# A change to a kernel

A Trainium2 kernel in raw Bass. Each change is traced through the code before it is run; then its result is given, and at the end why.

## The inputs

From the reference program:

~~~python
D_MODEL = 2048
BATCH = 1
SEQ = 256
DEPTH = 1
CHUNK = 64
CONV_WIDTH = D_MODEL
CONV_K = 3
SSM_WIDTH = D_MODEL // 2
SSM_GROUP = 16
SSM_GROUPS = SSM_WIDTH // SSM_GROUP
SSM_STATE = 64
DT_MIN = 0.001
DT_MAX = 0.1
RMS_EPS = 1e-6
_SIZES = (CONV_WIDTH, CONV_WIDTH, CONV_WIDTH, CONV_WIDTH,
          SSM_WIDTH, SSM_WIDTH,
          D_MODEL, D_MODEL)
N_IN = int(sum(_SIZES))
SPLITS = tuple(int(s) for s in np.cumsum(_SIZES)[:-1])
HEAD_DIM = 64
ATTN_WIDTH = D_MODEL // 2
RWKV_WIDTH = D_MODEL - ATTN_WIDTH
N_ATTN_HEADS = ATTN_WIDTH // HEAD_DIM
N_RWKV_HEADS = RWKV_WIDTH // HEAD_DIM
DILATED_PATTERNS = ((128, 1), (512, 4), (2048, 16))
REL_BUCKETS = 32
REL_MAX_DIST = 2048
RWKV_DECAY_RANK = max(32, int(round(1.8 * RWKV_WIDTH ** 0.5 / 32)) * 32)
RWKV_A_RANK = max(32, int(round(1.8 * RWKV_WIDTH ** 0.5 / 32)) * 32)
RWKV_GATE_RANK = max(32, int(round(0.6 * RWKV_WIDTH ** 0.8 / 32)) * 32)
IN_COLS = 3 * ATTN_WIDTH + RWKV_COLS
GN_EPS = 64e-5
def setup_inputs(seed=0):
    out = dict(first_inputs(seed))
    for name, value in second_inputs(seed + 1).items():
        if name != "x":
            out[name + "_2"] = value
    return out
def setup_inputs(seed=0):
    import zlib
    import numpy as np
    out = dict(_drawn_inputs(seed))
    spreads = {}
    factors = {'norm_g': 4.303,
     'a_re': 64.0,
     'a_im': 64.0,
     'log_dt': 64.0,
     'b_re': 64.0,
     'b_im': 64.0,
     'c_re': 64.0,
     'c_im': 64.0,
     'b_glu': 64.0,
     'rwkv_w_up_2': 2.884,
     'rwkv_a0_2': 3.196,
     'rwkv_k_k_2': 28.604,
     'rwkv_ln_w_2': 2.88,
     'rwkv_ln_b_2': 7.432}
    for name, (base, spread) in spreads.items():
        noise = np.random.default_rng([zlib.crc32(name.encode()), seed]).standard_normal(out[name].shape)
        drawn = base * np.exp(spread * noise) if base else spread * noise
        out[name] = __import__('jax').numpy.asarray(drawn.astype(out[name].dtype))
    for name, factor in factors.items():
        out[name] = (out[name] * factor).astype(out[name].dtype)
    return out
~~~

## The kernel

This version passes the check below. Parts that the changes do not touch are left out, as marked.

~~~python
import math
from contextlib import ExitStack
import numpy as np
import concourse.bass as bass
from concourse import mybir
F32 = mybir.dt.float32
F32R = mybir.dt.float32r
BF16 = mybir.dt.bfloat16
ALU = mybir.AluOpType
ACT = mybir.ActivationFunctionType
AX = mybir.AxisListType
P = 128
# ... lines 13 to 24 left out
CH = 64
# ... lines 26 to 58 left out
CCOLS = {}
# ... lines 60 to 65 left out
NCONST = _c
# ... lines 67 to 77 left out
class Links:
    def __init__(self, eng, sem):
        self.eng, self.sem, self.base, self.k, self.per, self.i = eng, sem, 0, 0, 0, None
# ... lines 81 to 87 left out
    def loop(self, i, per, start=0):
        self.turned = self.base + self.k
        self.base, self.k, self.i, self.per = self.turned - per * start, 0, i, per
    def done(self, turns):
        assert self.k == self.per, f"the loop's body has {self.k} links"
        self.base, self.k, self.i = self.turned + self.per * turns, 0, None
def hybrid_kernel(nc, wmain, wdown, bst_dram, cst_dram, par_dram, const_dram, x_dram, lora_dram,
                  gup_dram, bias_dram, out_dram):
    ctx = ExitStack()
    with ctx:
        base = -(-nc.sbuf_base // 64) * 64
        ctx.enter_context(nc.sbuf_tensor("arena", [P, nc.sbuf_usable_end // 4 - base // 4 - 32], F32))
        K = 1024
        def at(name, offset, shape, dtype=F32):
            return nc.alloc_sbuf_tensor_at(name, [P, *shape], dtype, offset=base + offset)
        def sem(name):
            return ctx.enter_context(nc.semaphore(name))
# ... lines 105 to 109 left out
        const = at("const", 66 * K, [NCONST])
# ... lines 111 to 156 left out
        sv = {n: wk("s_" + n, 48 + i / 8, [STATE_TILES]) for i, n in enumerate(
            ["dt", "theta", "kk", "t0", "t1", "t2", "abs", "sin", "cos", "er", "den", "lr", "li",
# ... lines 159 to 172 left out
        ba, br = abr[:, 0, :, :], abr[:, 1, :, :]
# ... lines 174 to 178 left out
        bkc = wk("bk_chunk", 32, [8, 2, CH])
        ga, *grs = (wk(n, o, [2, 8, CH]) for n, o in (("g_a", 88), ("g_r_even", 36), ("g_r_odd", 92)))
        st = wk("stack", 48, [8, 2, CH])
        bkt = wk("bk_tokens", 52, [8, P])
        mat = {n: wk("m_" + n, o, [8, CH]) for n, o in [
            ("n", 96), ("f", 98), ("nt", 40), ("w", 42), ("n2", 44), ("n2t", 46), ("n4", 56),
            ("n4t", 58), ("md", 60)]}
        xv = at("x_chunk", small + 6 * K, [8, CH])
        state = wk("state", 62, [8, CH])
        gsb = [at("out_gate_a", small + 2 * K, [4, L]), wk("out_gate_b", 72, [4, L])]
        gsq, grt = wk("gn_square", 76, [8, CH]), wk("gn_root", 78, [8, CH])
        vt = wk("v_tok", 100, [2, P])
# ... lines 191 to 198 left out
        main = ctx.enter_context(nc.psum_tensor("ps_main", [P, 4, 512], F32))
        aux = ctx.enter_context(nc.psum_tensor("ps_aux", [P, 4, 512], F32))
# ... lines 201 to 205 left out
        def cst(name):
            c, w = CCOLS[name]
            return const[:, c:c + w]
# ... lines 209 to 231 left out
            sem("ya_ready"), sem("gelu_ready"), sem("yb_ready"), sem("glu_out"), sem("yo_ready"), sem("m_ready"))
        res_ready, sq_ready = sem("res_ready"), sem("sq_ready")
        out_stored = sem("out_stored")
        norm_sum, norm_root, ms_ready = sem("norm_sum"), sem("norm_root"), sem("ms_ready")
        lora_loaded, gup_loaded = sem("lora_loaded"), sem("gup_loaded")
        lo_shifted, lo_act, up_mm, up_act = sem("lo_shifted"), sem("lo_act"), sem("up_mm"), sem("up_act")
        affine_par, act_log, rkv_out, kk_ready, kk_clamped, kk_root, kk_unit = (
            sem(n) for n in ("affine_par", "act_log", "rkv_out", "kk_ready", "kk_clamped", "kk_root", "kk_unit"))
        affine_ready, decay_sum, decay_excl, decay_exp, rk_ready, bonus_ready, head_mm = (
            sem(n) for n in ("affine_ready", "decay_sum", "decay_excl", "decay_exp", "rk_ready", "bonus_ready", "head_mm"))
        staged, core_mm, core_act, core_dve = sem("staged"), sem("core_mm"), sem("core_act"), sem("core_dve")
        core_pre, core_start = sem("core_pre"), sem("core_start")
        gn_mm, gn_mean, gn_sq, gn_var, gn_log, gn_root, gn_done = (
            sem(n) for n in ("gn_mm", "gn_mean", "gn_sq", "gn_var", "gn_log", "gn_root", "gn_done"))
        gu_mm, gate_sb, gr_taken, gate_mixed, rwh_ready = (
            sem(n) for n in ("gu_mm", "gate_sb", "gr_taken", "gate_mixed", "rwh_ready"))
        bias_loaded = [sem("bias_loaded0"), sem("bias_loaded1")]
        bias_ready, sc_mm, vt_mm, vt_sb, e_ready, max_ready, p_ready, pn_ready, pt_mm, pt_sb, o_mm, att_ready = (
            sem(n) for n in ("bias_ready", "sc_mm", "vt_mm", "vt_sb", "e_ready", "max_ready", "p_ready",
                             "pn_ready", "pt_mm", "pt_sb", "o_mm", "att_ready"))
        rwkv_ready, act_ready = sem("rwkv_ready"), sem("act_ready")
# ... lines 253 to 257 left out
        def hrow(h):
            return slice(64 * h, 64 * h + 64)
        GO = 1
        SCAN_BU, SCAN_IN, SCAN_Y = 0, (0, 1, 4, 5), 9
        KINDS = ("za", "v", "cg", "bg", "ga") * 2
        def conv_bank(p):
            return p - p // 5
        def bu_at(t):
            return aux[:, (0, 1, 3, 2)[t], :].rearrange("p (a n) -> p a n", a=2)
# ... lines 267 to 282 stand in the diff
            return banks[hrow(h), j // 4, (L + j * CH) % 512:(L + j * CH) % 512 + CH]
        PART = (4, 4, 4, 2, 2)
        def steps(names, left_out, name, last):
            order = list(names)
            k, n = order.index(name), 1
            while last and k - n >= 0 and order[k - n] in left_out:
                n += 1
# ... lines 290 to 292 left out
        def _(sp):
# ... lines 294 to 315 left out
            for c, (j0, j1) in enumerate(OUT_PIECES):
# ... lines 317 to 320 left out
        def _(pool):
            link = Links(pool, pool_link)
            pool.sem_inc(h_ready, GO)
# ... lines 324 to 330 left out
            def scan_out(i, t):
# ... lines 332 to 334 left out
                pool.wait_ge(h_ready, i * TPB + t + GO)
                nc.gpsimd.tensor_tensor(o1, gs[t % 2][:, :, :], cb, ALU.mult)
                link(nc.gpsimd.tensor_tensor(o2, gs[t % 2][:, :, :], sb_, ALU.mult))
                if t == 0:
                    pool.wait_ge(h_used, i * TPB + GO)
# ... lines 340 to 342 left out
            def scan_block(i, last=False):
                scan_out(i, 0)
                scan_out(i, 1)
                if not last:
                    pool.wait_ge(h_ready, i * TPB + 2 + GO)
                scan_out(i, 2)
                scan_out(i, 3)
                if not last:
                    pool.wait_ge(bu_ready, i * TPB + TPB)
                    scan_b(i + 1)
                    pool.wait_ge(h_used, i * TPB + TPB + GO)
                    scan_c(i + 1)
            def c_part(part, a, b):
# ... lines 356 to 359 left out
                dst = cp[:, :, :, part, :].rearrange("p a b c -> p (a b) c")
                nc.gpsimd.tensor_tensor(dst, cw[:, 0, :, :], cw[:, 1, :, :], ALU.subtract).then_inc(c_prime, 1)
                pool.wait_ge(c_prime, part + 1)
            pool.wait_ge(ssq_ready, 1)
            pool.dma_start(const[:, :], const_dram).then_inc(const_loaded, 16)
# ... lines 365 to 374 left out
            link.done(SB - 1)
# ... lines 376 to 396 left out
            with pool.Fori(1, PAIRS // 2) as i:
                for s in range(2):
                    pool.wait_ge(e_ready, i * 4 + (2 * s - 2 + GO))
# ... lines 400 to 402 left out
        def _(act):
            def split_hi(n, width=U):
# ... lines 405 to 408 left out
                nc.scalar.activation(whi[:, s, 0:width], raw[:, s, 0:width], ACT.Copy).then_inc(hi_ready, 1)
# ... lines 410 to 412 left out
            for counted in (pt_sb, ga_copied):
                act.sem_inc(counted, GO)
# ... lines 415 to 436 left out
            def normal_hi(k):
                j0, j1 = PIECES[k]
                act.wait_ge(xn_ready, k + 1)
                nc.scalar.activation(xh[:, j0:j1, :], x0[:, j0:j1, :], ACT.Copy).then_inc(xhi_ready, 1)
# ... lines 441 to 449 left out
            for b in range(8):
# ... lines 451 to 455 left out
                if b == 3:
                    act.wait_ge(ssq_ready, 1)
                    nc.scalar.activation(tmp[:, 0, :], aux[:, 3, 0:L], ACT.Sqrt, bias=eps0, scale=1.0 / D).then_inc(root_ready, 1)
# ... lines 459 to 464 left out
                drain(ACT.Copy, uraw[:, b, :], bank(At(g0 + b)), At(g0 + b))
# ... lines 466 to 495 left out
            def trig(i):
                act.wait_ge(frac_ready, i + 1)
                act.wait_ge(h_ready, i * TPB + GO)
# ... lines 499 to 503 left out
            def conv(i, i0, last=False):
                for p, kind in enumerate(KINDS):
# ... lines 506 to 521 left out
                    elif kind == "v":
                        finished(n + 1)
                        act.wait_ge(bank_free[(g.c - 3) % 4], At(g.c - 3, 8, i).turns(4, 1))
                        drain(ACT.Copy, vbuf, bank(g), g)
# ... lines 526 to 543 left out
            for b in range(16):
                split_hi(At(n0 + 2 * b + 3))
                split_hi(At(n0 + 2 * b + 4))
                if b == 0:
                    act.wait_ge(y_used, SB + GO)
# ... lines 549 to 555 left out
            for b in range(16):
                split_hi(At(n0 + 2 * b + 3))
                split_hi(At(n0 + 2 * b + 4))
                if b in (2, 4, 6, 8):
# ... lines 560 to 562 left out
                    nc.scalar.activation(ybh[:, j:j + 2, :], ug[:, j:j + 2, :], ACT.Copy).then_inc(ybh_ready, 1)
# ... lines 564 to 572 left out
            for b in range(16):
                split_hi(At(n0 + b + 3))
                act.wait_ge(f_ready, b + 1)
                nc.scalar.activation(mh[:, b, :], f[:, b % 2, :], ACT.Copy).then_inc(mh_ready, 1)
# ... lines 577 to 586 left out
            def root(src, dst, scale, eps="eps"):
                nc.scalar.activation(dst, src, ACT.Sqrt, bias=cst(eps), scale=scale).then_inc(norm_root, 1)
# ... lines 589 to 604 left out
            for b in range(24):
                split_hi(At(n0 + 2 * b + 3))
                split_hi(At(n0 + 2 * b + 4))
                if b < 8:
                    act.wait_ge(up_mm, b + 1)
                    nc.scalar.activation(sw[:, b, :], aux[:, b % 2, 0:L], ACT.Sigmoid, bias=par_c("w0", b))
                    nc.scalar.activation(aa[:, b, :], aux[:, 2 + b % 2, 0:L], ACT.Sigmoid, bias=par_c("a0", b))\
                        .then_inc(up_act, 1)
                if 1 <= b <= 8:
                    j = b - 1
                    act.wait_ge(rkv_out, j + 1)
                    nc.scalar.activation(bb[:, j, :], kr[:, j, :], ACT.Copy, scale=par_c("k_k", j))
                    nc.scalar.activation(rs[:, j, :], kr[:, j, :], ACT.Square, scale=par_c("k_k", j)).then_inc(kk_ready, 1)
                if b in (9, 10):
                    act.wait_ge(up_act, 8)
                    act.wait_ge(affine_par, 1)
                    for j in range(4 * b - 36, 4 * b - 32):
                        ins = nc.scalar.activation(ba[:, j, :], aa[:, j, :], ACT.Identity, bias=gg[:, j:j + 1],
# ... lines 623 to 637 left out
                if b in (17, 18):
                    act.wait_ge(kk_unit, 1)
                    act.wait_ge(rkv_out, 16)
                    for j in range(4 * b - 68, 4 * b - 64):
                        ins = nc.scalar.activation(rs[:, j, :], rr[:, j, :], ACT.Copy, scale=par_c("r_k", j))
                    ins.then_inc(rk_ready, 1)
            def aux_all(lo_, hi_):
                return aux[:, lo_:hi_, :].rearrange("p b n -> p (b n)").rearrange("p (j n) -> p j n", n=L)
            def exps(p):
                for h in range(2):
                    act.wait_ge(max_ready, 2 * p + h + 1)
                    for q, w in enumerate((slice(0, P), slice(P, 384))):
# ... lines 650 to 652 left out
            def values(p):
                act.wait_ge(vt_mm, p + 1 + GO)
                if p:
                    act.wait_ge(o_mm, p)
                nc.scalar.activation(vt[:, :, :].rearrange("p b n -> p (b n)"), aux[:, 2 + p % 2, L:2 * L], ACT.Copy)\
                    .then_inc(vt_sb, 1)
            def probs(p):
# ... lines 660 to 662 left out
                for h in range(2):
                    ins = nc.scalar.activation(pt[:, h, :], aux[:, h, 0:384], ACT.Copy)
# ... lines 665 to 680 left out
            def wout_hi():
                split_hi(At(n0 + first[0] + 3))
                first[0] += 1
            def out_gate(c):
                act.wait_ge(gu_mm, 4 * (c // 2) + 4)
                half = gsb[c // 2]
                nc.scalar.activation(half[:, 2 * (c % 2):2 * (c % 2) + 2, :].rearrange("p j n -> p (j n)"),
                                     main[:, c % 2, :], ACT.Copy).then_inc(gate_sb, 1)
            def gate_weight():
                act.wait_ge(gate_mixed, 1)
                for j in range(8):
                    g = gsb[j // 4][:, j % 4, :]
                    nc.scalar.activation(g, g, ACT.Copy, scale=par_c("ln_w", j))
            def toks(i):
                return slice(i * CH, (i + 1) * CH)
            def square(i):
                act.wait_ge(gn_mean, i + 1)
                nc.scalar.activation(gsq[:, :, :], vr[:, :, toks(i)], ACT.Square).then_inc(gn_sq, 1)
            def variance(i):
                act.wait_ge(gn_mm, 2 * i + 2)
                nc.scalar.activation(grt[:, :, :].rearrange("p j n -> p (j n)"), aux[:, 2, :], ACT.Copy).then_inc(gn_var, 1)
            def group_root(i, src):
                nc.scalar.activation(grt[:, :, :].rearrange("p j n -> p (j n)"), src, ACT.Ln, bias=cst("gneps"),
                                     scale=1.0 / 64).then_inc(gn_log, 1)
                act.wait_ge(gn_log, i + 1)
                nc.scalar.activation(grt[:, :, :], grt[:, :, :], ACT.Exp, scale=-0.5).then_inc(gn_root, 1)
            def rwkv_high(i, t):
                act.wait_ge(gn_done, i + 1)
                nc.scalar.activation(rwh[:, :, t], vr[:, :, t], ACT.Copy).then_inc(rwh_ready, 1)
            out_gate(0)
            out_gate(1)
            probs(PAIRS - 1)
            out_gate(2)
            out_gate(3)
            def core(i, last):
                def copy(name, dst):
# ... lines 717 to 760 stand in the diff
            square(NCH - 1)
            nc.scalar.activation(gg[:, 0:1], cst("eps"), ACT.Ln)
            act.wait_ge(gn_mm, 2 * NCH)
            group_root(NCH - 1, aux[:, 2, :])
            wout_hi()
            rwkv_high(3, toks(3))
            assert first[0] == KB
            n0 = UNIT0["woutb"]
            def x3_high(j):
                g = At(BLOCK0["woutb"] + j)
                act.wait_ge(bank_free[g.c % 4], g.turns(4, 1))
                nc.scalar.activation(x3h[:, j, :], x[:, j, :], ACT.Copy, scale=par_c("norm2", j)).then_inc(x3h_ready, 1)
# ... lines 773 to 779 left out
            def ffn(i):
                for b in range(4):
                    split_hi(At(n0 + 2 * b + 3, 8, i))
                    split_hi(At(n0 + 2 * b + 4, 8, i))
                    if b == 0 and i is None:
                        act.wait_ge(norm_sum, 2)
                        root(aux[:, 3, 0:L], tmp[:, 0, :], 1.0 / D)
# ... lines 787 to 792 left out
            def down(i, c=0, last=False):
                for b in range(4):
# ... lines 795 to 801 left out
                    ins = nc.scalar.activation(xj, xj, ACT.Copy, scale=par_c("final2", j))
# ... lines 803 to 808 left out
            root(aux[:, 3, 0:L], tmp[:, 0, :], 1.0 / D)
        @block.vector
        def _(dve):
            V = nc.vector
            link = Links(dve, dve_link)
            for counted in (bu_used, y_used, e_ready, att_ready):
                dve.sem_inc(counted, GO)
# ... lines 816 to 821 left out
            def bank(g):
                return main[:, g.c % 4, 0:L]
# ... lines 824 to 914 left out
                    link(V.scalar_tensor_tensor(s["t1"], s["kk"], -PI_B, s["t0"], ALU.mult, ALU.add))
# ... lines 916 to 922 left out
                    link(V.tensor_tensor(s["t1"], rho[:, :], s["sin"], ALU.mult))
# ... lines 924 to 945 left out
            def scan_in(i, t):
# ... lines 947 to 954 left out
                dve.wait_ge(bu_used, i * TPB + (t + 1) + GO)
                dve.wait_ge(h_ready, i * TPB + max(t - 1, 0) + GO)
# ... lines 957 to 968 left out
            def conv(i, i0=0, last=False):
                for p, kind in enumerate(KINDS):
# ... lines 971 to 974 left out
                    if p == SCAN_Y:
                        dve.wait_ge(h_used, k * TPB + TPB + GO)
# ... lines 977 to 1073 left out
            for b in range(3):
# ... lines 1075 to 1090 left out
                dst = lo[:, :] if b == 0 else f[:, b - 1, :]
# ... lines 1092 to 1146 left out
            def stage(i):
                t = tokens(i)
                for h in range(2):
                    V.tensor_copy(bkc[hrow(h), :, h, :], bb[hrow(h), :, t])
                    ins = V.tensor_copy(bkc[hrow(h), :, 1 - h, :], kr[hrow(h), :, t])
                ins.then_inc(staged, 1)
            def tokens(i):
                return slice(i * CH, (i + 1) * CH) if isinstance(i, int) else bass.ds(i * CH, CH)
            def scores(p):
# ... lines 1156 to 1158 left out
                for h in range(2):
# ... lines 1160 to 1163 left out
                    dve.wait_ge(e_ready, 2 * p + h + 1 + GO)
# ... lines 1165 to 1180 left out
            for b in range(24):
                step(At(n0), b)
                s, c = divmod(b, 3)
                if c == 0 and s >= 2:
                    dve.wait_ge(vt_mm, s - 1 + GO)
                    dve.wait_ge(sc_mm, s - 1)
                V.tensor_tensor(qkv[:, 3 * (s % 2) + c, :], main[:, b % 2, 0:L], rstd[:, :], ALU.mult).then_inc(qk_free[b % 2], 1)
# ... lines 1188 to 1200 left out
            def mask(name, h):
                c, w = CCOLS[name]
                if h is None:
                    return const[:, c:c + w].unsqueeze(1).to_broadcast([P, 8, w])
                return const[hrow(h), c:c + w].unsqueeze(1).to_broadcast([64, 8, w])
            def flat(t):
                return t[:, :, :].rearrange("p j n -> p (j n)")
            def by_head(banks):
                return heads(banks).rearrange("p (j n) -> p j n", n=CH)
            def masked_products(h, banks, r):
                cm, _ = CCOLS["maskg"]
                both = banks.rearrange("p b (j n) -> p (b j) n", n=P)
                m = const[:, cm:cm + P].unsqueeze(1).to_broadcast([P, 8, P])
                V.tensor_tensor(ga[:, h, :, :], both[:, :, 0:CH], m[:, :, 0:CH], ALU.mult)
                return V.tensor_tensor(r[:, h, :, :], both[:, :, CH:P], m[:, :, CH:P], ALU.mult)
            def diagonal_t():
                for h in range(2):
                    ins = V.tensor_tensor(mat["nt"][hrow(h), :, :], ga[hrow(h), h, :, :], mask("mdiagt", h), ALU.mult)
                return ins
            def diagonal(banks):
                return V.tensor_tensor(mat["n"][:, :, :], by_head(banks), mask("mdiag", None), ALU.mult)
            def rest(banks):
                return V.tensor_tensor(mat["f"][:, :, :], by_head(banks), mask("moff", None), ALU.mult)
            cm, _ = CCOLS["eye64"]
            eye = const[:, cm:cm + CH].unsqueeze(1).to_broadcast([P, 8, CH])
            stage(0)
# ... lines 1227 to 1230 left out
            masked_products(0, main[:, 0:2, :], grs[0]).then_inc(gr_taken, 1)
            dve.wait_ge(core_pre, 2)
            link(masked_products(1, main[:, 2:4, :], grs[0]))
            outputs(PAIRS - 1)
            link(V.memset(state[:, :, :], 0.0))
            dve.wait_ge(core_pre, 3)
            diagonal(A)
            rest(A)
            link(diagonal_t())
            V.tensor_tensor(mat["w"][:, :, :], mat["nt"][:, :, :], eye, ALU.add).then_inc(core_start, 1)
            def gate_bonus(c):
                dve.wait_ge(gate_sb, 2 * c + 2)
# ... lines 1243 to 1247 left out
            def centre(i):
                dve.wait_ge(gn_mm, 2 * i + 1)
                t = vr[:, :, tokens(i)]
                V.scalar_tensor_tensor(t, aux[:, 3, :].rearrange("p (j n) -> p j n", n=CH), -1.0 / 64, t, ALU.mult, ALU.add)\
                    .then_inc(gn_mean, 1)
            def group_out(i):
                dve.wait_ge(gn_root, i + 1)
                t = vr[:, :, tokens(i)]
                link(V.tensor_tensor(t, t, grt[:, :, :], ALU.mult))
                for c in range(2):
                    half = vr[:, 4 * c:4 * c + 4, tokens(i)]
                    ins = V.tensor_tensor(half, half, gsb[c][:, :, tokens(i)], ALU.mult)
                link(ins)
                V.tensor_tensor(t, t, sw[:, :, tokens(i)], ALU.add).then_inc(gn_done, 1)
            def rwkv_low(n, t):
                dve.wait_ge(rwh_ready, n)
                return V.tensor_tensor(rwl[:, :, t], vr[:, :, t], rwh[:, :, t].bitcast(F32), ALU.subtract)
            n0 = UNIT0["wouta"]
            taken, added = [0], [0]
            def wout_lo():
                split_lo(At(n0 + taken[0] + 3))
                taken[0] += 1
            def wout_add():
                j = added[0]
                link(V.scalar_tensor_tensor(x[:, j, :], x[:, j, :], par_c("final_g", j), rstd2[:, :], ALU.mult, ALU.mult))
                dve.wait_ge(unit_used, n0 + j + 1)
                V.tensor_tensor(x[:, j, :], x[:, j, :], main[:, j % 2, 0:L], ALU.add).then_inc(wa_free[j % 2], 1)
                added[0] += 1
            def chunk(i, last=False):
                def mm(name):
                    dve.wait_ge(core_mm, i * len(MM) + MM[name] + GO)
                def done(name, ins):
                    ins.then_inc(core_dve, steps(DV, DV_NEXT, name, last))
                    dve.wait_ge(core_dve, i * len(DV) + DV[name])
                def take(name, dst):
                    mm(name)
                    done(name, V.tensor_copy(flat(dst), heads(OUT[name])))
                def plus(name, dst, old):
                    mm(name)
# ... lines 1287 to 1347 stand in the diff
            wout_lo()
            wout_add()
            group_out(NCH - 1)
            wout_lo()
            rwkv_low(3, tokens(3)).then_inc(rwkv_ready, 1)
            wout_add()
            wout_add()
# ... lines 1355 to 1398 left out
            link.done(FB // 2 - 1)
# ... lines 1400 to 1429 left out
        def _(pe):
            for counted in (h_used, vt_mm, core_mm):
                pe.sem_inc(counted, GO)
            def unit(n, out, xs_, kb0, kbs, first, last, split=None):
# ... lines 1434 to 1436 left out
                for kk in range(kbs):
                    w = slice(kk * P, (kk + 1) * P)
# ... lines 1439 to 1484 left out
            def scan_bu(i):
                pe.wait_ge(b_loaded, i * 16 + 16)
                pe.wait_ge(u_staged, i + 1)
                pe.wait_ge(bu_used, i * TPB + GO)
                pe.wait_ge(y_used, i + GO)
# ... lines 1490 to 1496 left out
            def scan_y(i):
                pe.wait_ge(c_staged, i + 1)
                pe.wait_ge(bu_used, i * TPB + TPB + GO)
                pe.wait_ge(h_ready, i * TPB + TPB + GO)
# ... lines 1501 to 1508 left out
            with pe.Fori(0, SB) as i:
                for p, kind in enumerate(KINDS):
# ... lines 1511 to 1515 left out
                    if kind == "cg":
                        pe.wait_ge(ga_copied, i * 2 + p // 5 + GO)
# ... lines 1518 to 1525 left out
            with pe.Fori(0, 4) as i:
                for b in range(4):
                    if b == 2:
                        pe.wait_ge(ga_copied, KB + GO)
# ... lines 1530 to 1561 left out
            for j in range(8):
# ... lines 1563 to 1568 left out
                cols = slice(j * P, (j + 1) * P)
                nc.tensor.matmul(aux[:, j % 2, 0:L], lora[0:64, cols], lo[0:64, :], start=True, stop=True)
                nc.tensor.matmul(aux[:, 2 + j % 2, 0:L], lora[64:128, cols], lo[64:128, :], start=True, stop=True)\
                    .then_inc(up_mm, 1)
            def over_heads(src):
                for c0, c1 in ((0, 1), (2, 3), (1, 0), (3, 2)):
                    for h, c in ((0, c0), (1, c1)):
                        ins = nc.tensor.matmul(aux[hrow(h), c, :], cst("hones")[hrow(h), hrow(h)],
                                               src[hrow(h), 2 * c:2 * c + 2, :].rearrange("p j n -> p (j n)"),
# ... lines 1578 to 1595 left out
            def pair_scores(p):
# ... lines 1597 to 1600 left out
                pe.wait_ge(e_ready, 2 * p + GO)
                for h in range(2):
                    out = main[:, 2 + h, :]
                    nc.tensor.matmul(out[:, 0:P], q[hrow(h), 0:P], k[hrow(h), 0:P], start=True, stop=True)
                    ins = nc.tensor.matmul(out[:, P:384], q[hrow(h), P:L], k[hrow(h), :], start=True, stop=True)
                ins.then_inc(sc_mm, 1)
            def pair_values(p):
                pe.wait_ge(qk_free[3 * p % 2], (3 * p + 2) // 2 + 1)
                if p >= 2:
                    pe.wait_ge(att_ready, p - 1 + GO)
                for b in range(2):
                    ins = nc.tensor.transpose(aux[:, 2 + p % 2, L + b * P:L + (b + 1) * P],
                                              qkv[:, 3 * (p % 2) + 2, b * P:(b + 1) * P], cst("ident"))
                ins.then_inc(vt_mm, 1)
            def pair_probs(p):
                pe.wait_ge(pn_ready, 2 * p + 2)
                pe.wait_ge(pt_sb, p + GO)
                for h in range(2):
                    for b in range(3):
                        ins = nc.tensor.transpose(aux[:, h, b * P:(b + 1) * P], eb[:, h, b * P:(b + 1) * P], cst("ident"))
                ins.then_inc(pt_mm, 1)
            def pair_output(p):
                pe.wait_ge(pt_sb, p + 1 + GO)
                pe.wait_ge(vt_sb, p + 1)
                for h in range(2):
                    out = aux[hrow(h), 2 + p % 2, 0:L]
                    nc.tensor.matmul(out, vt[:, 0, hrow(h)], pt[:, h, 0:L], start=True, stop=False)
                    ins = nc.tensor.matmul(out[:, P:L], vt[:, 1, hrow(h)], pt[:, h, L:384], start=False, stop=True)
# ... lines 1629 to 1632 left out
            for b in range(24):
# ... lines 1634 to 1636 left out
                whole(At(n0 + 2 * b), main[:, b % 2, 0:L], ns)
# ... lines 1638 to 1648 left out
            cm, _ = CCOLS["eye64"]
            def toks(i):
                return slice(i * CH, (i + 1) * CH)
            PAIRED = [(h, (k + 4 * h) % 8) for k in range(8) for h in range(2)]
            def every_head(banks, fn):
                for h, j in PAIRED:
                    ins = nc.tensor.matmul(head(banks, j, h), *fn(j, h), start=True, stop=True)
                return ins
            def by_halves(banks, fn):
                for b in range(2):
                    for h in range(2):
                        c = b ^ h
                        nc.tensor.matmul(banks[hrow(h), c, L * (1 - c):L * (2 - c)], zero_b[hrow(h), :], mask_b[hrow(h), 0:L],
# ... lines 1662 to 1667 stand in the diff
                        ins = nc.tensor.matmul(head(banks, j, h), *fn(j, h), start=False, stop=(j % 4 == 3))
                return ins
            def with_a_and_r(i, h, banks):
                for j in range(8):
                    ins = nc.tensor.matmul(banks[:, j // 4, (j % 4) * P:(j % 4 + 1) * P],
                                           bkc[hrow(h), j, :, :].rearrange("p a n -> p (a n)"),
                                           abr[hrow(h), :, j, toks(i)], start=True, stop=True)
                return ins
            def a_with_b(i, banks):
                return every_head(banks, lambda j, h: (ba[hrow(h), j, toks(i)], bkc[hrow(h), j, h, :]))
            def gate_block(j):
                cols = slice(j * P, (j + 1) * P)
                out = main[:, j // 2 % 2, (j % 2) * L:(j % 2 + 1) * L]
# ... lines 1681 to 1684 left out
            def sum_heads(src, out):
                nc.tensor.matmul(out.rearrange("p (j n) -> p j n", n=CH), cst("hones"), src, start=True, stop=True)\
                    .then_inc(gn_mm, 1)
# ... lines 1688 to 1697 left out
            pe.wait_ge(gate_sb, 2)
            with_a_and_r(0, 0, main[:, 0:2, :]).then_inc(core_pre, 1)
            with_a_and_r(0, 1, main[:, 2:4, :]).then_inc(core_pre, 1)
            pair_output(PAIRS - 1)
            a_with_b(0, A).then_inc(core_pre, 1)
# ... lines 1703 to 1705 left out
            pe.wait_ge(att_ready, PAIRS + GO)
            n0 = UNIT0["wouta"]
            blocks = [0]
            def wout(count):
                for _ in range(count):
                    j, k = divmod(blocks[0], 8)
                    s, out, w = (n0 + j) % RING, main[:, j % 2, 0:L], slice(k * P, k * P + P)
                    if k == 0:
                        pe.wait_ge(lo_ready, n0 + j + 1)
                        if j >= 2:
                            pe.wait_ge(wa_free[j % 2], j // 2)
                    nc.tensor.matmul(out, whi[:, s, w], atth[:, k, :], start=(k == 0), stop=False)
                    nc.tensor.matmul(out, whi[:, s, w], attl[:, k, :], start=False, stop=False)
                    ins = nc.tensor.matmul(out, wlo[:, s, w], atth[:, k, :], start=False, stop=(k == 7))
                    if k == 7:
                        ins.then_inc(unit_used, 1)
                    blocks[0] += 1
            for i in range(NCH):
                last = i == NCH - 1
                def dv(name, back=0):
                    pe.wait_ge(core_dve, (i - back) * len(DV) + DV[name])
                def ac(name, back=0):
                    pe.wait_ge(core_act, (i - back) * len(AC) + AC[name])
                def done(name, ins):
# ... lines 1730 to 1743 stand in the diff
                for h, j in PAIRED:
# ... lines 1745 to 1833 stand in the diff
            wout(6)
            pe.wait_ge(gn_sq, NCH)
            sum_heads(gsq[:, :, :], aux[:, 2, :])
            wout(10)
            assert blocks[0] == 8 * KB
            pe.wait_ge(rwkv_ready, 1)
            n0, g0 = UNIT0["woutb"], BLOCK0["woutb"]
# ... lines 1841 to 1866 left out
            nc.tensor.matmul(aux[:, 3, 0:L], cst("ones"), acc[:, 0, :], start=True, stop=False)
            pe.wait_ge(sq_ready, 3 * KB)
            nc.tensor.matmul(aux[:, 3, 0:L], cst("ones"), sq[:, 0, :], start=False, stop=True).then_inc(norm_sum, 1)
# ... lines 1870 to 1876 left out
def _stream(w_in, w_out_a, w_glu, w_out_b, w_o, w_in_2, w_out_2, w_gate_up):
    def blk(start, j):
        return slice(start + j * P, start + (j + 1) * P)
    v, bg, cg, za, u, zb, ga, gb = (0, 2048, 4096, 6144, 8192, 9216, 10240, 12288)
# ... lines 1881 to 1885 left out
    for j in range(16):
        for start in (za, v, cg, bg, ga):
# ... lines 1888 to 1926 left out
        at, w = CCOLS[name]
# ... lines 1928 to 1967 left out
        at, w = PCOLS[name]
# ... lines 1969 to 2009 left out
~~~

## The check

Each version is built for the chip and then run in the instruction-level simulator with its race detector on. The run must end, and the outputs must be finite and agree with the reference within bounds. A version can fail by a data race, a semaphore race, a deadlock, NaN or inf, wrong values, a read of memory that it has not written, or a refusal by the build. The simulator fills memory that was never written with NaN and refuses most reads of bytes that still belong to an earlier tile.

## Change 1, to the kernel above

~~~diff
--- before.py
+++ after.py
@@ -267,16 +267,17 @@
         OUT_PIECES = ((0, 4), (4, 8), (8, 12), (12, 14), (14, 16))
         PIECES = ((0, 2), (2, 4), (4, 8), (8, 12), (12, 16))
         MM = {n: k + 1 for k, n in enumerate(
-            ["n2", "n2t", "vt", "n4", "n4t", "w2", "n8", "w4", "bkt", "w8", "x", "qt", "q", "md", "q2", "g0", "g1",
+            ["n2", "n2t", "vt", "n4", "n4t", "w2", "x", "w4", "n8", "bkt", "w8", "qt", "q", "q2", "md", "g0", "g1",
              "g2", "mt", "n", "sa", "y", "s"])}
         DV = {n: k + 1 for k, n in enumerate(
-            ["n2t", "n4t", "w2", "w4", "w8", "qt", "t1", "gm0", "g1", "gm1", "sa", "nf", "w1", "s"])}
-        AC = {n: k + 1 for k, n in enumerate(["n2", "vt", "n4", "n8", "bkt", "x", "q", "md", "q2", "mt", "y"])}
+            ["n2", "n4", "w2", "w4", "w8", "qt", "t1", "q2", "gm0", "g1", "gm1", "nf", "sa", "w1", "s"])}
+        AC = {n: k + 1 for k, n in enumerate(["n2t", "vt", "n4t", "x", "n8", "bkt", "q", "md", "mt", "sa", "y"])}
         MM_NEXT, DV_NEXT = ("g0", "g2", "n", "s"), ("gm0", "gm1", "nf", "w1", "s")
         A, B, C = aux[:, 0:2, :], aux[:, 2:4, :], main[:, 2:4, :]
-        OUT = {"n2": A, "n2t": C, "vt": B, "n4": A, "n4t": C, "w2": B, "n8": A, "w4": C, "bkt": B, "w8": A, "x": C,
-               "qt": B, "q": A, "md": C, "q2": B, "g1": C, "mt": A, "n": C, "sa": B, "y": A}
-        G0, G2, S = aux[:, 0:2, :], aux[:, 2:4, :], aux[:, 2, :]
+        OUT = {"n2": A, "n2t": C, "vt": B, "n4": A, "n4t": C, "w2": B, "x": A, "w4": B, "n8": C, "bkt": A, "w8": C,
+               "qt": A, "q": C, "q2": A, "md": C, "g1": C, "mt": C, "n": B, "sa": A, "y": C}
+        EXCHANGED = ("n2t", "n4t", "n8", "q", "md")
+        G0, G2, S = B, A, aux[:, 2, :]
         def heads(banks):
             return banks.rearrange("p b n -> p (b n)")[:, L:L + 8 * CH]
         def head(banks, j, h):
@@ -717,44 +718,52 @@
                     act.wait_ge(core_mm, i * len(MM) + MM[name] + GO)
                     nc.scalar.activation(dst[:, :, :].rearrange("p j n -> p (j n)"), heads(OUT[name]), ACT.Copy)\
                         .then_inc(core_act, 1)
-                copy("n2", mat["n2"])
-                if i:
-                    square(i - 1)
-                    wout_hi()
+                def exchanged(name, dst):
+                    act.wait_ge(core_mm, i * len(MM) + MM[name] + GO)
+                    for h in range(2):
+                        ins = nc.scalar.activation(dst[hrow(h), :, :].rearrange("p j n -> p (j n)"),
+                                                   heads(OUT[name])[hrow(1 - h), :], ACT.Copy)
+                    ins.then_inc(core_act, 1)
+                wout_hi()
+                exchanged("n2t", mat["n2t"])
                 act.wait_ge(core_mm, i * len(MM) + MM["vt"] + GO)
                 for h in range(2):
                     ins = nc.scalar.activation(st[hrow(1 - h), :, h, :], heads(OUT["vt"])[hrow(1 - h), :]
                                                .rearrange("p (j n) -> p j n", n=CH), ACT.Copy)
                 ins.then_inc(core_act, 1)
-                copy("n4", mat["n4"])
-                wout_hi()
-                copy("n8", mat["n2"])
+                if i:
+                    square(i - 1)
+                exchanged("n4t", mat["n4t"])
+                copy("x", xv)
+                exchanged("n8", mat["n2"])
                 act.wait_ge(core_mm, i * len(MM) + MM["bkt"] + GO)
                 for h in range(2):
                     ins = nc.scalar.activation(bkt[:, 4 * h:4 * h + 4, :].rearrange("p j n -> p (j n)"), OUT["bkt"][:, h, :], ACT.Copy)
                 ins.then_inc(core_act, 1)
-                copy("x", xv)
                 if i:
                     variance(i - 1)
+                exchanged("q", mat["n"])
+                exchanged("md", mat["md"])
                 wout_hi()
-                copy("q", mat["n"])
-                copy("md", mat["md"])
-                copy("q2", mat["n4"])
                 if i:
                     act.wait_ge(gn_var, i)
                     group_root(i - 1, grt[:, :, :].rearrange("p j n -> p (j n)"))
                 else:
                     gate_weight()
                 copy("mt", mat["n2"])
+                act.wait_ge(core_mm, i * len(MM) + MM["sa"] + GO)
+                nc.scalar.activation(st[hrow(1), :, 1, :], heads(OUT["sa"])[hrow(1), :].rearrange("p (j n) -> p j n", n=CH),
+                                     ACT.Copy).then_inc(core_act, 1)
                 if last:
                     act.wait_ge(staged, NCH)
                     rwkv_high(1, slice(0, 2 * CH))
                     rwkv_high(2, toks(2))
-                else:
-                    wout_hi()
                 act.wait_ge(core_mm, i * len(MM) + MM["y"] + GO)
                 nc.scalar.activation(vr[:, :, toks(i)], heads(OUT["y"]).rearrange("p (j n) -> p j n", n=CH), ACT.Copy)\
                     .then_inc(core_act, 1)
+                if not last:
+                    wout_hi()
+                    wout_hi()
             for i in range(NCH):
                 core(i, i == NCH - 1)
             wout_hi()
@@ -1287,61 +1296,57 @@
                     done(name, V.tensor_tensor(flat(dst), flat(old), heads(OUT[name]), ALU.add))
                 if i:
                     centre(i - 1)
-                take("n2t", mat["n2t"])
+                take("n2", mat["n2"])
                 if not i:
                     gate_bonus(0)
+                wout_lo()
                 if i:
-                    wout_lo()
                     wout_add()
-                take("n4t", mat["n4t"])
-                for h in range(2):
-                    V.memset(st[hrow(h), :, h, :], 0.0)
+                take("n4", mat["n4"])
                 plus("w2", mat["w"], mat["w"])
                 plus("w4", mat["w"], mat["w"])
+                if not last:
+                    mm("bkt")
+                    stage(i + 1)
                 plus("w8", mat["w"], mat["w"])
-                wout_lo()
-                wout_add()
-                if not last:
-                    stage(i + 1)
                 take("qt", mat["nt"])
                 done("t1", V.tensor_tensor(mat["n2t"][:, :, :], mat["nt"][:, :, :], eye, ALU.add))
                 if not i:
                     gate_bonus(1)
+                take("q2", mat["n4"])
+                wout_lo()
+                wout_add()
                 if not last:
                     mm("g0")
                     done("gm0", masked_products(0, G0, grs[(i + 1) % 2]))
                 plus("g1", mat["n4t"], mat["n2t"])
-                wout_lo()
                 if not last:
                     mm("g2")
                     done("gm1", masked_products(1, G2, grs[(i + 1) % 2]))
-                    wout_add()
+                    diagonal_t()
                     mm("n")
                     diagonal(OUT["n"])
-                    diagonal_t()
-                if last:
+                    done("nf", rest(OUT["n"]))
+                else:
                     group_out(i - 1)
                 mm("sa")
-                for h in range(2):
-                    ins = V.tensor_copy(st[hrow(h), :, h, :], by_head(OUT["sa"])[hrow(h), :, :])
-                done("sa", ins)
+                done("sa", V.tensor_copy(st[hrow(0), :, 0, :], by_head(OUT["sa"])[hrow(0), :, :]))
                 if not last:
-                    done("nf", rest(OUT["n"]))
                     done("w1", V.tensor_tensor(mat["w"][:, :, :], mat["nt"][:, :, :], eye, ALU.add))
-                if i and not last:
-                    group_out(i - 1)
-                if not last:
-                    wout_lo()
-                    wout_add()
-                if last:
-                    rwkv_low(1, slice(0, 2 * CH))
-                    rwkv_low(2, tokens(2))
-                if not last:
+                    if i:
+                        group_out(i - 1)
                     mm("s")
                     link(V.tensor_tensor(state[:, :, :], state[:, :, :],
                                          S.rearrange("p (j n) -> p j n", n=CH), ALU.add))
                     done("s", V.tensor_tensor(state[:, :, :], state[:, :, :], pc[:, :, i:i + 1].to_broadcast([P, 8, CH]),
                                               ALU.mult))
+                    wout_lo()
+                    wout_add()
+                    wout_lo()
+                    wout_add()
+                else:
+                    rwkv_low(1, slice(0, 2 * CH))
+                    rwkv_low(2, tokens(2))
             for i in range(NCH):
                 chunk(i, i == NCH - 1)
             centre(NCH - 1)
@@ -1662,6 +1667,12 @@
                                          start=True, stop=False)
                 for h, j in PAIRED:
                     nc.tensor.matmul(head(banks, j, h), *fn(j, h), start=False, stop=False)
+            def second_halves(banks, fn):
+                for k in range(8):
+                    for r in range(2):
+                        h, j = 1 - r, (k + 4 * (1 - r)) % 8
+                        ins = nc.tensor.matmul(head(banks, j, h), *fn(j, h), start=False, stop=(j % 4 == 3))
+                return ins
             def by_whole(banks, fn):
                 for j in range(8):
                     for h in range(2):
@@ -1730,14 +1741,22 @@
                     ins.then_inc(core_mm, steps(MM, MM_NEXT, name, last))
                 def prod(name, w, v):
                     done(name, every_head(OUT[name], lambda j, h: (mat[w][hrow(h), j, :], mat[v][hrow(h), j, :])))
+                def two(one, other):
+                    for (h, j), n in zip(PAIRED, range(16)):
+                        for name, w, v in (one, other) if n % 2 else ():
+                            for g, c in ((0, PAIRED[n - 1][1]), (1, j)):
+                                right = mat[v][hrow(g), c, :] if v else const[hrow(g), cm:cm + CH]
+                                ins = nc.tensor.matmul(head(OUT[name], c, 1 - g if name in EXCHANGED else g),
+                                                       mat[w][hrow(g), c, :], right, start=True, stop=True)
+                            if n == 15:
+                                done(name, ins)
                 if i:
                     dv("w1", 1)
                     ac("y", 1)
                     sum_heads(vr[:, :, toks(i - 1)], aux[:, 3, :])
                 else:
                     pe.wait_ge(core_start, 1)
-                prod("n2", "nt", "n")
-                prod("n2t", "n", "nt")
+                two(("n2", "nt", "n"), ("n2t", "n", "nt"))
                 if i:
                     dv("s", 1)
                     pe.wait_ge(gn_mean, i)
@@ -1745,89 +1764,77 @@
                     ins = nc.tensor.matmul(head(OUT["vt"], j, 1 - h), vr[hrow(h), j, toks(i)], const[hrow(h), cm:cm + CH],
                                            start=True, stop=True)
                 done("vt", ins)
-                if not i:
-                    pe.wait_ge(gate_sb, 4)
-                wout(2)
-                ac("n2")
-                dv("n2t")
-                prod("n4", "n2t", "n2")
-                prod("n4t", "n2", "n2t")
+                dv("n2")
+                ac("n2t")
+                two(("n4", "n2t", "n2"), ("n4t", "n2", "n2t"))
                 ac("vt")
                 prod("w2", "n2", "w")
-                wout(2)
-                ac("n4")
-                dv("n4t")
-                prod("n8", "n4t", "n4")
-                wout(2)
+                dv("n4")
+                by_halves(OUT["x"], lambda j, h: (ba[hrow(h), j, toks(i)], state[hrow(h), j, :]))
+                done("x", second_halves(OUT["x"], lambda j, h: (ga[hrow(1 - h), h, j, :], st[hrow(1 - h), j, h, :])))
+                ac("n4t")
                 dv("w2")
-                prod("w4", "n4", "w")
+                two(("w4", "n4", "w"), ("n8", "n4t", "n4"))
+                ac("x")
                 for j in range(8):
                     ins = nc.tensor.transpose(OUT["bkt"][:, j // 4, (j % 4) * P:(j % 4 + 1) * P],
                                               bkc[:, j, :, :].rearrange("p a n -> p (a n)"), cst("ident"))
                 done("bkt", ins)
-                wout(2)
-                ac("n8")
                 dv("w4")
-                prod("w8", "n2", "w")
-                wout(1)
-                ac("bkt")
-                by_halves(OUT["x"], lambda j, h: (ba[hrow(h), j, toks(i)], state[hrow(h), j, :]))
-                done("x", by_whole(OUT["x"], lambda j, h: (ga[:, h, j, :], st[:, j, h, :])))
                 if i:
                     pe.wait_ge(gn_sq, i)
                     sum_heads(gsq[:, :, :], aux[:, 2, :])
-                if not last:
-                    wout(2)
+                if not i:
+                    pe.wait_ge(gate_sb, 4)
+                wout(2)
+                ac("n8")
+                prod("w8", "n2", "w")
+                wout(3)
+                ac("bkt")
                 dv("w8")
+                two(("qt", "f", "w"), ("q", "w", "f"))
+                wout(3)
+                dv("qt")
+                ac("q")
+                two(("q2", "nt", "n"), ("md", "w", None))
                 if i:
                     pe.wait_ge(gn_var, i)
-                prod("qt", "f", "w")
-                prod("q", "w", "f")
-                ac("x")
-                done("md", every_head(OUT["md"], lambda j, h: (mat["w"][hrow(h), j, :], const[hrow(h), cm:cm + CH])))
-                wout(2 if not last else 1)
-                dv("qt")
-                ac("q")
-                prod("q2", "nt", "n")
                 if not last:
                     pe.wait_ge(staged, i + 2)
                     done("g0", with_a_and_r(i + 1, 0, G0))
-                    wout(1)
                 else:
                     wout(2)
-                ac("q2")
                 dv("t1")
+                dv("q2")
                 ac("md")
                 prod("g1", "n4", "n2t")
                 if not last:
                     done("g2", with_a_and_r(i + 1, 1, G2))
-                wout(2)
-                if not last:
-                    dv("gm0")
+                else:
+                    wout(2)
                 dv("g1")
                 prod("mt", "md", "n4t")
                 if not last:
-                    wout(2)
+                    dv("gm0")
                     done("n", a_with_b(i + 1, OUT["n"]))
-                    wout(3)
                     dv("gm1")
                 else:
                     wout(2)
                 ac("mt")
                 done("sa", every_head(OUT["sa"], lambda j, h: (mat["n2"][hrow(h), j, :], xv[hrow(h), j, :])))
-                if not last:
-                    wout(3)
+                wout(3 if not last else 2)
                 dv("sa")
+                ac("sa")
                 by_halves(OUT["y"], lambda j, h: (state[hrow(h), j, :], br[hrow(h), j, toks(i)]))
                 done("y", by_whole(OUT["y"], lambda j, h: (st[:, j, h, :], grs[i % 2][:, h, j, :])))
                 if not last:
-                    wout(2)
+                    dv("nf")
                     for j in range(8):
                         for h in range(2):
                             ins = nc.tensor.matmul(S[hrow(h), j * CH:(j + 1) * CH], bkt[:, j, hrow(h)], st[:, j, h, :],
                                                    start=True, stop=True)
                     done("s", ins)
-                    wout(6)
+                    wout(21)
                 assert blocks[0] == 8 * sum(PART[:i + 1])
             pe.wait_ge(core_act, NCH * len(AC))
             sum_heads(vr[:, :, toks(NCH - 1)], aux[:, 3, :])
~~~

### Trace

1. The diff, hunk by hunk.
 - Tables: new orders for `MM` (23), `DV` (now 15) and `AC` (11); new `OUT` map over A = aux banks 0-1, B = aux 2-3, C = main 2-3; `EXCHANGED`; `G0 = B`, `G2 = A`.
 - ACT `core`: `exchanged` copies swap halves, `n2`, `n4` and `q2` leave, `n2t`, `n4t` and half of `sa` arrive, `wout_hi` moves.
 - DVE `chunk`: takes `n2`, `n4`, `q2`; drops the `st` memset; `stage` waits for `bkt`; `nf`, `group_out`, `wout_lo`, `wout_add` move.
 - PE helpers: `second_halves`, `two`.
 - PE chunk body: new order, banks, waits and `wout` counts.

2. Do the tables match the issue order? PE issues n2, n2t, vt, n4, n4t, w2, x, w4, n8, bkt, w8, qt, q, q2, md, g0, g1, g2, mt, n, sa, y, s, which is `MM`. `two` calls `done` for one, then other, at n = 15. DVE issues n2, n4, w2, w4, w8, qt, t1, q2, gm0, g1, gm1, nf, sa, w1, s, which is `DV`. ACT issues n2t, vt, n4t, x, n8, bkt, q, md, mt, sa, y, which is `AC`. On the last chunk, `steps` gives g1 = 2, mt = 2, sa = 2 for PE, and g1 = 2, sa = 3 (gm1, nf skipped) for DVE. The counts agree.

3. `wout` blocks. Chunks 0 to 2: 2+3+3+3+21 = 32. Last: 2+3+3+2+2+2+2 = 16. `PART` gives 32, 64, 96, 112, and 6+10 end at 128. `wout_hi` and `wout_lo`: 4+4+4+2 = 14, plus two after the loop = 16. `wout_add`: 3+4+4+2 = 13, plus 3 = 16. All close.

4. Can the weight pipeline deadlock? The ring's exact size is left out. A three-slot ring would already stop the old order (split n0+3 needed before PE could pass `ac("n4")`), so at least four slots exist; take four. Chunk 0: split n0+3 needs unit n0-1, finished. Split n0+4 comes after q2/md, and PE has done 2+3+3 = 8 blocks, so unit 0 is used. `wout_add` 0 needs the same unit. At the end, splits n0+5 and n0+6 need 16 and 24 blocks, inside `wout(21)` (blocks 11 to 31). Unit 3 starts at block 24 and needs add 1, which needs unit 1 at 16. Chunk 1: split n0+7 needs block 32, issued before PE asks for `ac("n2t")`; n0+8 needs block 40 = 32+8; add 4 needs the same; unit 7 at block 56 needs add 5, which needs block 48. Last chunk: n0+15 needs 96, n0+16 needs 104 = 96+8; adds 11 and 12 need 96 and 104. No cycle.

5. Bank A. n2 is read by DVE, `dv("n2")` precedes n4; `dv("n4")` precedes x; `ac("x")` precedes bkt; `ac("bkt")` precedes qt; `dv("qt")` precedes q2; `dv("q2")` precedes g2; `dv("gm1")` precedes sa; `dv("sa")` and `ac("sa")` precede the next n2. Closed.

6. Bank C. n2t, `ac("n2t")`, n4t, `ac("n4t")`, n8, `ac("n8")`, w8, `dv("w8")`, q, `ac("q")`, md, `ac("md")`, g1, `dv("g1")`, mt, `ac("mt")`, y, `ac("y", 1)`, next n2t. Closed.

7. Bank B. The sum into aux 3 follows `dv("w1", 1)`, later than nf. vt follows `dv("s", 1)` and `gn_mean`. w2 follows `ac("vt")`, w4 follows `dv("w2")`, the gsq sum into aux 2 follows `dv("w4")`, g0 follows `gn_var`, n follows `dv("gm0")`, and s into aux 2 follows `dv("nf")`. In chunk 0 no gsq sum exists, and `dv("w4")` frees B. Closed.

8. Do two engines meet in one bank? `sa` in A is read by DVE on `hrow(0)` and ACT on `hrow(1)`, possibly together. The Trainium skill's PSUM page says that collisions are per bank and 32-partition quadrant and that different quadrants of one bank run clean. Partitions 0-63 and 64-127 share none. The other simultaneous reads (such as n2/n2t, n4/n4t, w4/n8, qt/q, q2/md, n/mt) are in different banks.

9. Row tiles on PE. That PSUM page also warns of two row tiles writing one bank and quadrant. In `two`, row tile g always writes one half, h or 1-h, within a product, so quadrants differ. In x, the half changes row tile: `by_halves` ends with (0,7) in bank 1 from tile 0 and (1,3) in bank 0 from tile 1. `second_halves` starts with h=1, j=4, tile 0, bank 1 rows 64-127, last written by tile 1 at k=3; four pairs lie between. Next is h=0, j=0, tile 1, bank 0 rows 0-63, last written by tile 0 at k=3. At k=4, tile 0 goes to bank 0 rows 64-127, whose last tile 1 writer was the end of `by_halves`, with eight matmuls between. Matmuls start and complete in program order on TensorE, with fills overlapping only near neighbours, so no near pair collides. `stop` falls on j=3 and j=7, the last of each bank half.

10. Is dropping the `st` memset safe? `bkc[hrow(h), :, 1 - h]` holds kr, so the k rows of `ga[:, h]` are `hrow(1-h)`, where ACT puts vt. The removed product used zero rows. `second_halves` reads only `hrow(1-h)`, written by vt behind `ac("vt")`. y and s read all of `st`; the missing halves are `st[hrow(0), :, 0]` from DVE and `st[hrow(1), :, 1]` from ACT, both waited. No unwritten read.

11. Is `exchanged` correct? PE writes group g to half 1-g, and ACT reads `hrow(1 - h)` into `hrow(h)`; the list n2t, n4t, n8, q, md matches the five `exchanged` calls. md takes `v = None` and reads the identity at `cm`, set from `eye64`. The vt product already uses row group h and output half 1-h. Starts 0 and 64 with 64 rows are aligned.

12. Reuse of `mat`. n2: ACT's n8 lands after w2; mt lands after w8. n2t: t1 follows n4/n4t, and the next ACT write follows `dv("w1", 1)`, past g1. n4: q2 lands after w4/n8, and g1 waits `dv("q2")`. nt: `diagonal_t` follows the take of q2, its last PE reader. n: `diagonal` follows mm n, past q2. f: `rest` follows qt/q. w: w1 follows md. `diagonal_t` reads `ga` after the wait in `done("gm1")`; w1 reads nt after the waits in nf and sa.

13. `stage(i+1)` overwrites `bkc` after `mm("bkt")`, the last reader in chunk i; bkt needs only `ac("x")`, whose ACT chain needs no later DVE step. g0 waits `staged` i+2. `ga` is overwritten by gm0 after x, `grs[(i+1)%2]` after the y of chunk i-1.

14. Group norm. `variance(i-1)` waits `gn_mm` 2i; `group_out(i-1)` precedes s on DVE, so the next overwrite of `grt` is ordered through `dv("s", 1)`. Last chunk: `group_out(2)` precedes `mm("sa")`, while ACT waits for `gn_done` 3 after its sa copy; PE's sa needs only `ac("mt")`. No loop. The first `wout(2)` still follows `gate_sb` 4. `gate_weight` needs `gate_mixed`, whose increment is in left-out lines of `gate_bonus`; `gate_bonus(1)` precedes q2 on DVE and waits on nothing later that is printed.

15. Weighing. Every changed bank, matrix and count closes. The riskiest new access is the shortened x product with the memset gone, closed by `ga[hrow(1 - h), h, j, :], st[hrow(1 - h), j, h, :]` after `ac("vt")`; next is the shared read of sa, closed by the quadrant split. What remains is `xv` being written earlier over bytes whose former user is in left-out lines. The forecast is a pass.

Verdict before the run: it passes the check (chance of passing: 86 in 100).

### Result

The version failed with a data race.

~~~text
PsumBankConflict: PSUM bank conflict (core 0): PE WRITE(ps_aux) and the earlier PE WRITE(ps_aux) both use PSUM bank 5, partitions 64-95, and nothing orders them: the earlier instruction is PE instruction #10387 and engine PE is only synchronized with PE instructions through #10357. PSUM collision: two Tensor Engine matmuls from different row tiles (stationary operands at SBUF partitions 64 and 0, tiling mode 64x64) write the same PSUM bank quadrant (partitions 64-127 and 64-127) without ordering. The PE array runs different row tiles of one tiling mode concurrently; on trn2 this is NRT error 1004 (PSUM_COLLISION) at 4 or more fp32 columns per matmul and silently wrong sums at 1-2 columns.
Prior Instruction I-11018 :  PE Matmult out=[dt.float32@ps_aux_set+131776:[[2048, 64], [1, 64]]] in=[dt.float32@state_145_set+33216:[[512, 64], [1, 64]], dt.float32@ar_hat_123_set+263936:[[4096, 64], [1, 64]]] start_tensor_calc=False stop_tensor_calc=False tile_size=(64, 64) tile_position=(64, 64) 
Current Instruction I-11027 :  PE Matmult out=[dt.float32@ps_aux_set+131584:[[2048, 64], [1, 64]]] in=[dt.float32@stack_133_set+576:[[1024, 64], [1, 64]], dt.float32@g_a_130_set+768:[[1024, 64], [1, 64]]] start_tensor_calc=False stop_tensor_calc=False tile_size=(64, 64) tile_position=(0, 64) 
~~~

## Trying a fix

The message names two TensorE writes to `ps_aux` bank 5, the second bank of A, with no ordering. The prior write, at +131776, is the state product for h=1, j=7 in `by_halves`, from row tile 64. The current one, at +131584, is h=1, j=4, the first matmul of `second_halves`, from row tile 0, nine instructions later. The change's `second_halves` line for x replaced the 128-row `by_whole` with 64-row matmuls of the same tiling mode. Step 9 trusted distance and queue order, but neither orders row tiles. The repair here is to complete `by_halves` before `second_halves`. A count in `core_mm` on its last matmul, waited for by PE, does that while keeping the short product and the dropped memset. The y product still uses `by_whole`, and the other printed reuses by a different row tile follow waits.

~~~diff
--- before.py
+++ after.py
@@ -268,5 +268,5 @@
         PIECES = ((0, 2), (2, 4), (4, 8), (8, 12), (12, 16))
         MM = {n: k + 1 for k, n in enumerate(
-            ["n2", "n2t", "vt", "n4", "n4t", "w2", "x", "w4", "n8", "bkt", "w8", "qt", "q", "q2", "md", "g0", "g1",
+            ["n2", "n2t", "vt", "n4", "n4t", "w2", "xs", "x", "w4", "n8", "bkt", "w8", "qt", "q", "q2", "md", "g0", "g1",
              "g2", "mt", "n", "sa", "y", "s"])}
         DV = {n: k + 1 for k, n in enumerate(
@@ -1667,5 +1667,6 @@
                                          start=True, stop=False)
                 for h, j in PAIRED:
-                    nc.tensor.matmul(head(banks, j, h), *fn(j, h), start=False, stop=False)
+                    ins = nc.tensor.matmul(head(banks, j, h), *fn(j, h), start=False, stop=False)
+                return ins
             def second_halves(banks, fn):
                 for k in range(8):
@@ -1771,5 +1772,6 @@
                 prod("w2", "n2", "w")
                 dv("n4")
-                by_halves(OUT["x"], lambda j, h: (ba[hrow(h), j, toks(i)], state[hrow(h), j, :]))
+                done("xs", by_halves(OUT["x"], lambda j, h: (ba[hrow(h), j, toks(i)], state[hrow(h), j, :])))
+                pe.wait_ge(core_mm, i * len(MM) + MM["xs"] + GO)
                 done("x", second_halves(OUT["x"], lambda j, h: (ga[hrow(1 - h), h, j, :], st[hrow(1 - h), j, h, :])))
                 ac("n4t")
~~~

The wait on `xs` puts all of `by_halves`, whose matmuls complete in order, before the first `second_halves` write. `MM` becomes 24 entries, and printed waits take their counts from `MM` and `len(MM)`, so they shift together; `xs` is not next to a skipped name. PE waits only on its own earlier matmul, so no cycle appears. The risk left is a later fault of the large reorder, or a left-out line with a fixed count. Chance of passing: 80 in 100.

The patched version passed the check.

The pass confirms that a completion wait between `by_halves` and `second_halves` clears the message, and that no later fault was hidden; the patched version was not run on a chip. The patch cures the fault: `xs` is counted on the last matmul of `by_halves`, and PE waits for it. It gives up the overlap of the two halves of x on PE. The short product and the dropped memset stay, and the printed code shows no other place to mend.

## Why change 1 failed

The deciding rule is in the message and on the Trainium skill's PSUM page: different row tiles of one tiling mode may not write one bank quadrant at the same time, and software must synchronise them. Before the change, x ended with `by_whole`, whose operands span 128 partitions, so no two row tiles of one mode met in one quadrant of its banks. Eight matmuls lie between the named pair. Whether a chip would collide at that distance is not shown, because neither version was run on one.

The trace in hindsight. Step 9 went wrong. It found the exact pair and closed it with "fills overlapping only near neighbours, so no near pair collides". It treated in-order start and completion plus a distance of eight matmuls as an ordering. The PSUM page it cited asks for synchronisation between row tiles. The failing version has no `wait_ge` between `by_halves` and `second_halves` in x, which settles it; the patched version has one and passed.

Step 15 inherits the error: it calls the shortened x product closed by its data operands and `ac("vt")`, which order its inputs, not its output bank. Step 5's "Closed" for bank A covers only the hand-over from one product to the next and misses the conflict inside x.

Step 4 has a separate error. In the old `core`, `copy("n4", mat["n4"])` precedes the `wout_hi()` that makes split n0+3 in chunk 0, so `ac("n4")` did not need that split. The `copy("n8", mat["n2"])` came after it, but PE had issued eight blocks before `ac("n8")`, enough for unit 0, so this argument does not rule out a three-slot ring. The error did not cause the failure. Step 9's remark that the halves differ inside each `two` product holds, and the counts in steps 2 and 3 recount correctly.

To carry over. When an accumulation is split so that matmuls from a second row tile write a bank quadrant that the first row tile has just written, look for a wait on the first group's completion semaphore; queue order or a count of matmuls between them does not replace it.
